# A change to a kernel

A Trainium2 kernel in raw Bass for eight cores. Each change is traced through the code before it is run; then its result is given, and at the end why.

## The inputs

From the reference program:

~~~python
D_MODEL = 1024
BATCH = 8
SEQ = 2048
DEPTH = 1
SSM_WIDTH = D_MODEL // 2
SSM_GROUP = 16
SSM_GROUPS = SSM_WIDTH // SSM_GROUP
SSM_STATE = 64
HEAD_DIM = 64
ATTN_SLOTS = (D_MODEL // 2) // HEAD_DIM
ATTN_PATTERNS = ((128, 1), (512, 4), (2048, 16))
N_PATTERNS = len(ATTN_PATTERNS)
N_Q_HEADS = ATTN_SLOTS * N_PATTERNS
ATTN_WIDTH = ATTN_SLOTS * HEAD_DIM
ROPE_THETA = 500000.0
ROPE_DIM = HEAD_DIM // 4
BAND_BLOCK = 64
N_BRANCHES = 2
EPS = 1e-6
NEG_INF = -1e30
COL_SIZES = (SSM_WIDTH, SSM_WIDTH, N_Q_HEADS * HEAD_DIM, ATTN_WIDTH, ATTN_WIDTH, ATTN_WIDTH, N_BRANCHES * D_MODEL)
IN_WIDTH = int(sum(COL_SIZES))
SPLITS = tuple(int(s) for s in np.cumsum(COL_SIZES)[:-1])
def setup_inputs(seed: int = 0) -> dict:
    key = jax.random.key(seed)
    ks = jax.random.split(key, 20)
    f32 = jnp.float32
    G, P, H = SSM_GROUPS, SSM_STATE, SSM_GROUP
    nrm = lambda k, shape, scale: jax.random.normal(k, shape, f32) * scale
    x = jax.random.normal(ks[0], (BATCH, SEQ, D_MODEL), f32)
    norm_w = 1.0 + nrm(ks[1], (DEPTH, D_MODEL), 0.02)
    w_in = nrm(ks[2], (DEPTH, D_MODEL, IN_WIDTH), D_MODEL ** -0.5)
    b_gate = nrm(ks[3], (DEPTH, N_BRANCHES * D_MODEL), 0.02)
    q_norm_w = 1.0 + nrm(ks[4], (DEPTH, HEAD_DIM), 0.02)
    k_norm_w = 1.0 + nrm(ks[5], (DEPTH, HEAD_DIM), 0.02)
    ssm_lam_re = -0.5 + nrm(ks[6], (DEPTH, 2, G, P), 0.01)
    ssm_lam_im = jnp.pi * jnp.arange(P, dtype=f32)[None, None, None, :] + nrm(ks[7], (DEPTH, 2, G, P), 0.01)
    ssm_log_dt = jax.random.uniform(ks[8], (DEPTH, 2, G), f32, math.log(1e-3), math.log(1e-1))
    ssm_b_re = nrm(ks[9], (DEPTH, 2, G, P, H), (2.0 * H) ** -0.5)
    ssm_b_im = nrm(ks[10], (DEPTH, 2, G, P, H), (2.0 * H) ** -0.5)
    ssm_c_re = nrm(ks[11], (DEPTH, 2, G, H, P), (P / 2.0) ** -0.5)
    ssm_c_im = nrm(ks[12], (DEPTH, 2, G, H, P), (P / 2.0) ** -0.5)
    ssm_d = 1.0 + nrm(ks[13], (DEPTH, SSM_WIDTH), 0.1)
    w_glu = nrm(ks[14], (DEPTH, SSM_WIDTH, 2 * SSM_WIDTH), SSM_WIDTH ** -0.5)
    b_glu = nrm(ks[15], (DEPTH, 2 * SSM_WIDTH), 0.02)
    w_proj_ssm = nrm(ks[16], (DEPTH, SSM_WIDTH, D_MODEL), SSM_WIDTH ** -0.5)
    w_proj_attn = nrm(ks[17], (DEPTH, ATTN_WIDTH, D_MODEL), ATTN_WIDTH ** -0.5)
    w_out = nrm(ks[18], (DEPTH, D_MODEL, D_MODEL), D_MODEL ** -0.5)
    return {"x": x, "norm_w": norm_w, "w_in": w_in, "b_gate": b_gate,
            "q_norm_w": q_norm_w, "k_norm_w": k_norm_w,
            "ssm_lam_re": ssm_lam_re, "ssm_lam_im": ssm_lam_im, "ssm_log_dt": ssm_log_dt,
            "ssm_b_re": ssm_b_re, "ssm_b_im": ssm_b_im, "ssm_c_re": ssm_c_re, "ssm_c_im": ssm_c_im,
            "ssm_d": ssm_d, "w_glu": w_glu, "b_glu": b_glu,
            "w_proj_ssm": w_proj_ssm, "w_proj_attn": w_proj_attn, "w_out": w_out}
~~~

## The kernel

This version passes the check below. Parts that the changes do not touch are left out, as marked.

~~~python
import math
import numpy as np
import ml_dtypes
import concourse.bass as bass
import concourse.mybir as mybir
from concourse.bass_utils import run_bass_kernel_spmd
F32 = mybir.dt.float32
BF16 = mybir.dt.bfloat16
I32 = mybir.dt.int32
AF = mybir.ActivationFunctionType
ALU = mybir.AluOpType
AX = mybir.AxisListType
L = 2048
D = 1024
EPS = 1e-6
NCORES = 8
GELU = AF.Gelu_apprx_tanh
TWO_PI = 2 * math.pi
def host_consts():
    c = {}
    ident = np.eye(128, dtype=np.float32)
    c["c_ident"] = ident.astype(ml_dtypes.bfloat16)
    c["c_jdent"] = np.ascontiguousarray(ident[:, ::-1]).astype(ml_dtypes.bfloat16)
    c["c_identf"] = ident.copy()
    k = np.arange(128)[:, None]
    q = np.arange(256)[None, :]
    band = (np.abs((q - 64) - k) <= 64).astype(np.float32)
    edge = [band[:, 192:256], band[:, 64:192], band[:, 0:64]]
    masks = [band[:, 192:256], band[:, 64:256], band, band, band[:, 0:192], band[:, 0:64]] + edge + edge + [band[:, 64:192]]
    c["c_band"] = np.concatenate(masks, axis=1).astype(ml_dtypes.bfloat16)
    inv = 500000.0 ** (-np.arange(0, 16, 2, dtype=np.float32) / 16.0)
    pos = np.arange(L, dtype=np.float32)
    ang = pos[:, None] * inv[None, :]
    cos = np.cos(ang).astype(np.float32)
    sin = np.sin(ang).astype(np.float32)
    cc = np.concatenate([cos, cos], axis=1).reshape(16, 128, 16).transpose(1, 0, 2)
    ss = np.concatenate([-sin, sin], axis=1).reshape(16, 128, 16).transpose(1, 0, 2)
    c["c_rope"] = np.ascontiguousarray(np.stack([cc, np.concatenate([ss[:, :, 8:], ss[:, :, :8]], axis=2)], axis=2))
    tau = np.zeros((128, 17, 2, 16), np.float32)
    for j in range(9):
        tau[:, j, 0], tau[:, j, 1] = j, 8 - j
    for i in range(8):
        tau[:, 9 + i, 0], tau[:, 9 + i, 1] = 7 - i, i
    c["c_tau"] = tau.reshape(128, 17, 32)
    return c
CONST_SPECS = [("c_ident", [128, 128], BF16), ("c_jdent", [128, 128], BF16), ("c_identf", [128, 128], F32),
               ("c_band", [128, 1664], BF16), ("c_rope", [128, 16, 2, 16], F32),
               ("c_tau", [128, 17, 32], F32)]
IN_SPECS = [("x", [L, D]), ("norm_w", [D]), ("w_in", [D, 6144]), ("b_gate", [2048]), ("q_norm_w", [64]),
            ("k_norm_w", [64]), ("ssm_lam_re", [2, 32, 64]), ("ssm_lam_im", [2, 32, 64]), ("ssm_log_dt", [2, 32]),
            ("ssm_b_re", [2, 32, 64, 16]), ("ssm_b_im", [2, 32, 64, 16]), ("ssm_c_re", [2, 32, 16, 64]),
            ("ssm_c_im", [2, 32, 16, 64]), ("ssm_d", [512]), ("w_glu", [512, 1024]), ("b_glu", [1024]),
            ("w_proj_ssm", [512, 1024]), ("w_proj_attn", [512, 1024]), ("w_out", [D, D])]
def key_tokens(o, j):
    if o == 0:
        return 128 * j, 1
    if o == 1:
        return 512 * (j % 4) + j // 4, 4
    return j, 16
def attention_groups():
    out = [("C", i) for i in range(4)]
    for qb in range(4):
        out += [(kind, qb) for kind in ("A", "B", "E", "F")]
    return out
def score_tiles(kind, i):
    if kind == "C":
        return [(2, r, r, 16, 128, 128 * (r - 4 * i)) for r in range(4 * i, 4 * i + 4)]
    if kind in "AB":
        js = ((4 * i - 1, 0), (4 * i, 64), (4 * i + 1, 256)) if kind == "A" else (
            (4 * i + 2, 0), (4 * i + 3, 256), (4 * i + 4, 448))
        out = []
        for j, col in js:
            lo, hi = max(128 * j - 64, 512 * i), min(128 * j + 192, 512 * i + 512)
            if 0 <= j <= 15:
                out.append((0, j, lo, 1, hi - lo, col))
        return out
    out = []
    for k, r in enumerate((0, 1) if kind == "E" else (2, 3)):
        for j, q0, n, col in ((i - 1, 0, 64, 0), (i, 0, 128, 64), (i + 1, 64, 64, 192)):
            if 0 <= j <= 3:
                out.append((1, 4 * r + j, 4 * (128 * i + q0) + r, 4, n, 256 * k + col))
    return out
def score_cols(kind, i, t):
    if kind in "EF":
        return t.rearrange("p h (k n) -> p h k n", k=2)[:, :, :, 64 if i == 0 else 0:192 if i == 3 else 256]
    if kind == "A":
        return t[:, :, 64 if i == 0 else 0:512]
    if kind == "B":
        return t[:, :, 0:448 if i == 3 else 512]
    return t
GLIST = attention_groups()
NG = 20
NP = 16
def early_ring():
    out = [("u", n) for n in range(16)] + [("ut", n) for n in range(16)]
    for q in range(4):
        out += [("zb", 4 * q + v) for v in range(4)] + [("bex", 4 * q + v) for v in range(4)]
    for n in range(16):
        out += [("sf", n), ("sb", n)]
    return out
def late_ring():
    out = []
    for blk, tbs in ((0, (1, 2)), (1, (0, 3))):
        for gb in range(8):
            out += [("yf", 8 * blk + gb), ("yb", 8 * blk + gb)]
        for i in range(8):
            out.append(("gelu", 8 * blk + i))
        for k in range(2):
            for v in range(4):
                out += [(kind, 8 * blk + 4 * k + v) for kind in ("glu_h1", "glu_sg", "glu_sz")]
    for tb in range(4):
        for n in range(8):
            out += [(kind, 8 * tb + n) for kind in ("mix_m1", "mix_m2", "mix_ga", "mix_gb")]
        out += [("mix_res", 8 * tb + i) for i in range(8)]
    return out
EARLY = early_ring()
LATE = late_ring()
EBANK = {key: m % 8 for m, key in enumerate(EARLY)}
LBANK = {key: m % 8 for m, key in enumerate(LATE)}
GLU_TB = (1, 2, 0, 3)
class Names:
    pass
def build():
    nc = bass.Bass("TRN2", target_bir_lowering=False, dynamic_dma_scratch_size=4096)
    T, A, V, G, Y = nc.tensor, nc.scalar, nc.vector, nc.gpsimd, nc.sync
    dr = {}
    for name, shape in IN_SPECS:
        dr[name] = nc.dram_tensor(name, shape, F32, kind="ExternalInput").ap()
    for name, shape, dt in CONST_SPECS:
        dr[name] = nc.dram_tensor(name, shape, dt, kind="ExternalInput").ap()
    out_d = nc.dram_tensor("out", [L, D], F32, kind="ExternalOutput").ap()
    vtok_d = [nc.dram_tensor("vtok%d" % i, [L, 128], BF16).ap() for i in range(4)]
    szb_d = nc.dram_tensor("szb_d", [4, 128, L], BF16).ap()
    ut_d = nc.dram_tensor("ut_d", [128, 8192], BF16).ap()
    kall_d = nc.dram_tensor("kall_d", [16, 32, 15, 16], BF16).ap()
    wa_d = [nc.dram_tensor("wa_d%d" % i, [128, 8, 5, 128], BF16).ap() for i in range(1, 4)]
    wza_d = nc.dram_tensor("wza_d", [128, 8, 512], BF16).ap()
    wg_d = [nc.dram_tensor("wg_d%d" % i, [128, 8, 512], BF16).ap() for i in range(4)]
    wglu_d = nc.dram_tensor("wglu_d", [128, 4, 1024], BF16).ap()
    wps_d = nc.dram_tensor("wps_d", [128, 4, 1024], BF16).ap()
    wpa_d = nc.dram_tensor("wpa_d", [128, 4, 1024], BF16).ap()
    wo_d = nc.dram_tensor("wo_d", [128, 8, 1024], BF16).ap()
    sems = {}
    def S(name):
        if name not in sems:
            sems[name] = nc.semaphore(name).__enter__()
        return sems[name]
    M = Names()
    psum = nc.psum_tensor("ps", [128, 8, 512], F32).__enter__()
    ps = [psum[:, i, :] for i in range(8)]
    def sb(name, at, shape, dt):
        return nc.alloc_sbuf_tensor_at(name, shape, dt, offset=at)
    at = 4224
    M.ident = sb("s_ident", at, [128, 128], BF16)
    M.jdent = sb("s_jdent", at + 256, [128, 128], BF16)
    M.identf = sb("s_identf", at + 512, [128, 128], F32)
    M.band = sb("s_band", at + 1024, [128, 1664], BF16)
    M.rope = sb("s_rope", at + 4352, [128, 16, 2, 16], F32)
    M.wqkb = sb("wqkb", at + 6400, [128, 8, 64], BF16)
    M.M8 = sb("M8", at + 7424, [128, 32, 2, 2], F32)
    M.zst = sb("zst", at + 7936, [128, 32, 2], F32)
    M.nst = [sb("nst%d" % i, at + 8192 + 128 * i, [128, 4, 8], F32) for i in range(4)]
    M.stat = sb("stat", at + 8704, [128, 16, 4], F32)
    M.bias = sb("bias", at + 8960, [128, 24], F32)
    M.bgate, M.bglu = M.bias[:, 0:16], M.bias[:, 16:24]
    M.eps = sb("eps", at + 9056, [128, 1], F32)
    M.dT = sb("dT", at + 9088, [16, 32], F32)
    XNT, HB_, QK0, QK1, VA0, VA1 = 13440, 46208, 62592, 78976, 95360, 113792
    WA_, TMP, P2_, PT_, RD_, SX_, CA_, SCAN = 132224, 142464, 154752, 162944, 167040, 169088, 202112, 220544
    M.xnT = sb("xnT", XNT, [128, 8, L], BF16)
    M.HB = [sb("HB%d" % i, HB_ + 4096 * i, [128, L], BF16) for i in range(4)]
    M.QKT = [sb("QKT%d" % i, (QK0, QK1)[i], [128, 4, L], BF16) for i in range(2)]
    M.VA = [sb("VA%d" % i, (VA0, VA1)[i], [128, 3, 16, 192], BF16) for i in range(2)]
    M.WA = sb("WA", WA_, [128, 8, 5, 128], BF16)
    M.sq = [sb("sq%d" % i, TMP + 2048 * i, [128, 8, 64], F32) for i in range(2)]
    M.qn = [sb("qn%d" % i, TMP + 4096 + 1024 * i, [128, 8, 64], BF16) for i in range(2)]
    M.qbf = [sb("qbf%d" % i, TMP + 6144 + 1024 * i, [128, 8, 64], BF16) for i in range(4)]
    M.rp = [sb("rp%d" % i, TMP + 10240 + 1024 * i, [128, 2, 8, 16], F32) for i in range(2)]
    M.P2 = sb("PW", P2_, [128, 2, L], BF16)
    M.PT = [sb("PT%d" % i, a, [128, 2, 512], BF16) for i, a in enumerate((PT_, PT_ + 2048, HB_ + 12288, WA_ + 8192))]
    M.rden = sb("rden", RD_, [128, 512], F32)
    M.SX = sb("SX", SX_, [128, 32, 2, 258], BF16)
    M.CAre = sb("CAre", CA_, [128, 32, 9, 16], BF16)
    M.NCAim = sb("NCAim", CA_ + 9216, [128, 32, 9, 16], BF16)
    M.PRD = [sb("PRD%d" % i, SCAN + 512 * i, [128, 32, 2, 2], F32) for i in range(2)]
    M.SUM = [sb("SUM%d" % i, SCAN + 1024 + 256 * i, [128, 32, 2], F32) for i in range(2)]
    M.NEWR = sb("NEWR", SCAN + 1536, [128, 3, 8, 32, 2], F32)
    M.xin = [sb("xin%d" % i, SX_ + 4096 * i, [128, D], F32) for i in range(4)]
    M.xnb = [sb("xnb%d" % i, SX_ + 16384 + 2048 * i, [128, D], BF16) for i in range(3)]
    M.normw = sb("normw", SX_ + 22528, [128, D], F32)
    M.junk = sb("junk", SX_ + 26624, [128, D], BF16)
    M.Braw = sb("Braw", SX_ + 28672, [128, 2, 32, 16], F32)
    M.U = sb("U", SX_, [128, 2, 32, 8, 16], BF16)
    M.wU = sb("wU", QK1, [128, 8, 512], BF16)
    M.wqk = sb("wqk", QK1 + 8192, [128, 2, 64], F32)
    M.brow = sb("brow", QK1 + 8704, [24, 128], F32)
    M.drow = sb("drow", QK1 + 9216, [32, 16], F32)
    M.ldt = sb("ldt", QK1 + 9280, [16, 2, 2], F32)
    M.Bex = sb("Bex", QK1, [128, 32, 2, 128], BF16)
    M.UT = sb("UT", HB_, [128, 32, 256], BF16)
    M.tau = sb("s_tau", HB_, [128, 17, 32], F32)
    M.pex = sb("pw_ex", HB_ + 2176, [128, 17, 32], F32)
    M.pan = sb("pw_an", HB_ + 4352, [128, 2, 17, 32], F32)
    M.pki = sb("pw_ki", HB_ + 8704, [128, 2, 17, 32], I32)
    M.pkf = sb("pw_kf", HB_ + 8704, [128, 2, 17, 32], F32)
    M.LL = sb("LL", HB_ + 13056, [16, 3, 2, 128], F32)
    M.DT = sb("DT", HB_ + 16128, [128, 32], F32)
    M.wzb = sb("wzb", VA1, [128, 8, 512], BF16)
    M.AR = sb("pwr", VA1 + 8192, [128, 17, 32], F32)
    M.AI = sb("pwi", VA1 + 10368, [128, 17, 32], F32)
    M.NAI = sb("pwn", VA1 + 12544, [128, 9, 32], F32)
    M.ZZ = sb("ZZ", VA1 + 13696, [128, 8, 32], F32)
    M.LRI = sb("LRI", VA1 + 14720, [128, 2, 32], F32)
    M.E1 = sb("E1", VA1 + 14976, [128, 2, 32], F32)
    M.szb = [sb("szb%d" % i, VA1 + 15232 + 1024 * i, [128, 512], BF16) for i in range(3)]
    M.BB = sb("BB", P2_, [128, 2, 32, 16], F32)
    M.CC = sb("CC", P2_ + 4096, [128, 2, 2, 4, 128], F32)
    M.BAq = sb("BAq", P2_ + 4096, [128, 2, 8, 8, 16], BF16)
    M.SC = [sb("SC%d" % i, PT_ + 2048 * i, [128, 4, 8, 16], F32) for i in range(2)]
    M.BBb = sb("BBb", RD_, [128, 2, 32, 16], BF16)
    M.SCG = [sb("SCG%d" % i, SCAN + 2304 * i, [128, 4, 9, 16], F32) for i in range(2)]
    M.CT = sb("CT", SCAN + 4608, [128, 2, 32, 16], F32)
    M.Kall = [sb("Kall%d" % i, HB_ + 4096 + 1920 * i, [16, 4, 15, 16], BF16) for i in range(2)]
    M.Dm = sb("Dm", HB_ + 8192, [16, 32, 16], F32)
    M.Ktmp = [sb("Ktmp%d" % i, HB_ + 10240 + 256 * i, [16, 4, 16], F32) for i in range(2)]
    M.UTr = sb("UTr", QK0, [128, 32, 256], BF16)
    M.Wt = sb("Wt", VA0, [128, 32, 128], BF16)
    M.wglu = sb("wglu", VA0 + 8192, [128, 4, 1024], BF16)
    M.wza = sb("wza", WA_, [128, 8, 512], BF16)
    M.wps = sb("wps", TMP, [128, 4, 1024], BF16)
    M.szr = sb("szr", TMP + 8192, [128, L], BF16)
    M.Ysb = sb("Ysb", QK1, [128, 8, 512], BF16)
    M.YB = sb("YB", QK1 + 8192, [128, 8, 512], BF16)
    M.YH = sb("YH", VA1, [128, 4, L], BF16)
    M.YG = [sb("YG%d" % i, P2_ + 4096 * i, [128, 4, 512], BF16) for i in range(2)]
    M.sgt = [sb("sgt%d" % i, a, [128, 512], F32) for i, a in enumerate((VA1 + 16384, VA0 + 16384))]
    M.szt = [sb("szt%d" % i, a, [128, 512], F32) for i, a in enumerate((WA_ + 8192, RD_))]
    M.wg = [sb("wg%d" % i, SX_ + 8192 * i, [128, 8, 512], BF16) for i in range(4)]
    M.wo = sb("wo", CA_, [128, 8, 1024], BF16)
    M.wpa = sb("wpa", QK0, [128, 4, 1024], BF16)
    M.sga = [sb("sga%d" % i, QK0 + 8192 + 2048 * i, [128, 512], F32) for i in range(2)]
    M.sgb = [sb("sgb%d" % i, QK0 + 12288 + 2048 * i, [128, 512], F32) for i in range(2)]
    M.m1 = [sb("m1%d" % i, PT_ + 2048 * i, [128, 512], F32) for i in range(2)]
    M.mixT = [sb("mixT%d" % i, QK1 + 8192 * i, [128, 8, 512], BF16) for i in range(2)]
    M.xres = [sb("xres%d" % i, VA0 + 4096 * i, [128, D], F32) for i in range(2)]
    xnT, ident, identf = M.xnT, M.ident, M.identf
    VN = [M.VA[i][:].rearrange("p o j (h x) -> p o h j x", h=3)[:, :, 0:3:2] for i in range(2)]
    def mm(out, lhsT, rhs, start, stop):
        return T.matmul(out, lhsT, rhs, start=start, stop=stop, skip_group_check=True)
    def probs(hp, g):
        kind, i = GLIST[g]
        if kind == "C":
            return M.P2[:, :, 512 * i:512 * (i + 1)]
        k = (16 * hp + g - 4) % 3
        return M.PT[3 if k == 2 and hp == 3 else k][:]
    def chans(t, gb):
        c0 = 128 * (gb // 2)
        return t[:, :, c0:c0 + 128].rearrange("p t (g c h) -> p g t c h", g=4, c=2)[:, :, :, gb % 2, :]
    def freed(ring, m):
        kind = ring[m][0]
        return S(kind), sum(key[0] == kind for key in ring[:m + 1])
    def sync_program():
        def load_x(i):
            if i >= 4:
                Y.wait_ge(S("x_nb"), i - 3)
            Y.dma_start(out=M.xin[i % 4][:], in_=dr["x"][128 * i:128 * (i + 1), :]).then_inc(S("d_x%d" % (i % 4)), 16)
        load_x(0)
        Y.dma_start(out=M.normw[:], in_=dr["norm_w"].unsqueeze(0).broadcast_to([128, D])).then_inc(S("d_normw"), 16)
        for i in range(1, 4):
            load_x(i)
        Y.dma_start(out=M.tau[:], in_=dr["c_tau"]).then_inc(S("d_tau"), 16)
        for blk, nm in enumerate(("q_norm_w", "k_norm_w")):
            Y.dma_start(out=M.wqk[:, blk, :], in_=dr[nm].unsqueeze(0).broadcast_to([128, 64])).then_inc(S("d_wqk"), 16)
        Y.dma_start(out=M.rope[:], in_=dr["c_rope"]).then_inc(S("d_rope"), 16)
        for i in range(4, 6):
            load_x(i)
        for ri, nm in enumerate(("ssm_b_re", "ssm_b_im")):
            for d in range(2):
                Y.dma_start(out=M.Braw[:, ri, 16 * d:16 * d + 16, :],
                            in_=dr[nm][d].rearrange("(a b) p h -> (b p) a h", b=2)).then_inc(S("d_braw"), 16)
        for i in range(6, 9):
            load_x(i)
        for ri, nm in enumerate(("ssm_c_re", "ssm_c_im")):
            for d in range(2):
                for half in range(2):
                    Y.dma_start(out=M.CC[:, ri, d, :, 64 * half:64 * half + 64],
                                in_=dr[nm][d].rearrange("(gq g8) h p -> (g8 h) gq p", gq=4)).then_inc(S("d_cc"), 16)
        load_x(9)
        for nm, t in (("c_band", M.band), ("c_jdent", M.jdent)):
            Y.dma_start(out=t[:], in_=dr[nm]).then_inc(S("d_band"), 16)
# ... lines 291 to 309 left out
        def load_WA(hp):
            Y.wait_ge(S("pq"), 16 * hp)
            Y.wait_ge(S("v_mm"), 4 * hp)
            Y.wait_ge(S("c_wa%d" % hp), 80)
            Y.dma_start(out=M.WA[:], in_=wa_d[hp - 1]).then_inc(S("d_waq"), 16)
        v_orders(0)
        load_WA(1)
        for q in range(16):
            Y.wait_ge(S("zb"), q + 1)
            Y.dma_start(out=szb_d[q % 4, :, 512 * (q // 4):512 * (q // 4) + 512], in_=M.szb[q % 3][:]).then_inc(S("d_szb%d" % (q % 3)), 16)
        Y.wait_ge(S("ut"), 16)
# ... lines 321 to 373 left out
    def gpsimd_program():
        def w_in_cols(dst, c0, n, sem):
            G.dma_start(out=dst, in_=dr["w_in"][:, c0:c0 + n].rearrange("(kt p) n -> p kt n", p=128)).then_inc(S(sem), 16)
        def store_WA(hp):
            for blk, c0 in enumerate((1024, 1536, 2048, 2560, 3072)):
                w_in_cols(wa_d[hp - 1][:, :, blk, :], c0 + 128 * hp, 128, "c_wa%d" % hp)
        def rows(dst, name, sem):
            G.dma_start(out=dst, in_=dr[name].rearrange("(kt p) n -> p kt n", p=128)).then_inc(S(sem), 16)
        def load_WA(hp):
            for blk, c0 in enumerate((1024, 1536, 2048, 2560, 3072)):
                w_in_cols(M.WA[:, :, blk, :], c0 + 128 * hp, 128, "d_wa")
        def gt(out, in0, in1, op):
            return G.tensor_tensor(out=out, in0=in0, in1=in1, op=op)
        def gs(out, in0, s1, op0, s2=None, op1=None):
            if op1 is None:
                return G.tensor_scalar(out=out, in0=in0, scalar1=s1, scalar2=None, op0=op0)
            return G.tensor_scalar(out=out, in0=in0, scalar1=s1, scalar2=s2, op0=op0, op1=op1)
        pre = [0]
        def step(ins):
            ins.then_inc(S("gpre"), 1)
            pre[0] += 1
        def after():
            G.wait_ge(S("gpre"), pre[0])
# ... lines 397 to 431 left out
        ZZ, LRI = M.ZZ, M.LRI
# ... lines 433 to 462 left out
        gt(M.BB[:, 1], M.BB[:, 1], tmp2, ALU.add).then_inc(S("bb"), 1)
        G.wait_ge(S("bb"), 2)
        step(G.tensor_copy(out=M.BBb[:], in_=M.BB[:]))
        step(gs(M.NAI[:], M.AI[:, 0:9], -1.0, ALU.mult))
        for lo, hi, j in ((0, 16, 8), (16, 32, 0)):
            step(G.tensor_copy(out=M.M8[:, lo:hi, 0, 0:1], in_=M.AR[:, j, lo:hi].unsqueeze(2)))
            step(G.tensor_copy(out=M.M8[:, lo:hi, 1, 1:2], in_=M.AR[:, j, lo:hi].unsqueeze(2)))
            step(gs(M.M8[:, lo:hi, 0, 1:2], M.AI[:, j, lo:hi].unsqueeze(2), -1.0, ALU.mult))
            step(G.tensor_copy(out=M.M8[:, lo:hi, 1, 0:1], in_=M.AI[:, j, lo:hi].unsqueeze(2)))
        w_in_cols(M.wzb[:], 3584, 512, "d_wzb")
        G.wait_ge(S("ct"), 8)
        after()
        T1, T2 = M.SCG[0][:], M.SCG[1][:]
        for q in range(8):
            gsl = slice(4 * q, 4 * q + 4)
            cre = M.CT[:, 0, gsl, :].unsqueeze(2).broadcast_to([128, 4, 9, 16])
            cim = M.CT[:, 1, gsl, :].unsqueeze(2).broadcast_to([128, 4, 9, 16])
            ar = M.AR[:, 0:9, gsl].rearrange("p j g -> p g j").unsqueeze(3).broadcast_to([128, 4, 9, 16])
            ai = M.AI[:, 0:9, gsl].rearrange("p j g -> p g j").unsqueeze(3).broadcast_to([128, 4, 9, 16])
            nai = M.NAI[:, :, gsl].rearrange("p j g -> p g j").unsqueeze(3).broadcast_to([128, 4, 9, 16])
            step(gt(T1, cre, ar, ALU.mult))
            step(gt(T2, cim, ai, ALU.mult))
            after()
            step(gt(M.CAre[:, gsl], T1, T2, ALU.subtract))
            after()
            step(gt(T1, cre, nai, ALU.mult))
            step(gt(T2, cim, ar, ALU.mult))
            after()
            step(gt(M.NCAim[:, gsl], T1, T2, ALU.subtract))
            after()
            if q in (0, 2, 4):
                store_WA(1 + q // 2)
        G.memset(M.PRD[0][:], 0.0).then_inc(S("gca"), 1)
        G.wait_ge(S("sx0"), 1)
        G.wait_ge(S("sf"), 16)
        G.wait_ge(S("sb"), 16)
        G.wait_ge(S("zst"), 1)
        G.wait_ge(S("gca"), 1)
        prev = M.zst[:]
        for k in range(256):
            if k == 20:
                w_in_cols(wza_d, 512, 512, "c_wza")
            if k == 40:
                rows(wglu_d, "w_glu", "c_wglu")
            if k == 60:
                rows(wps_d, "w_proj_ssm", "c_wps")
            if k == 80:
                rows(wpa_d, "w_proj_attn", "c_wpa")
            if k in (100, 120, 140, 160):
                i = (k - 100) // 20
                w_in_cols(wg_d[i], (4096, 5120, 4608, 5632)[i], 512, "c_wg%d" % i)
            if k == 180:
                rows(wo_d, "w_out", "c_wo")
            b, i = divmod(k, 8)
            prd, tot, new = M.PRD[k % 2], M.SUM[k % 2], M.NEWR[:, b % 3, i]
            if k:
                G.wait_ge(S("scan_x"), k)
            gt(prd[:], M.M8[:], prev.unsqueeze(2).broadcast_to([128, 32, 2, 2]), ALU.mult).then_inc(S("scan_p"), 1)
            G.wait_ge(S("scan_p"), k + 1)
            gt(tot[:], prd[:, :, :, 0], M.SX[:, :, :, 2 + k], ALU.add).then_inc(S("scan_t"), 1)
            G.wait_ge(S("scan_t"), k + 1)
            if i == 0 and b >= 3:
                G.wait_ge(S("conv"), b - 2)
            gt(new, tot[:], prd[:, :, :, 1], ALU.add).then_inc(S("scan_x"), 1)
            prev = new
            if i == 7:
                G.wait_ge(S("scan_x"), k + 1)
                G.tensor_copy(out=M.SX[:, :, :, 2 + 8 * b:10 + 8 * b],
                              in_=M.NEWR[:, b % 3].rearrange("p s g r -> p g r s")).then_inc(S("conv"), 1)
        G.wait_ge(S("c_wo"), 16)
    def tensor_program():
        def x_tile(i):
            T.wait_ge(S("x_nb"), i + 1)
            if i >= 2:
                T.wait_ge(S("x_evA"), i - 1)
                T.wait_ge(S("x_evV"), i - 1)
            for half in range(2):
                pt = ps[4 + 2 * (i % 2) + half]
                for j in range(4):
                    kt = half * 4 + j
                    ins = mm(pt[:, j * 128:(j + 1) * 128], M.xnb[i % 3][:, kt * 128:(kt + 1) * 128], ident[:], True, True)
                ins.then_inc(S("x_tr"), 1)
        def proj(hp, i):
            n = 16 * hp + i
            if i == 0:
                T.wait_ge(S("d_waq"), 16 * hp) if hp else T.wait_ge(S("d_wa"), 80)
            if n >= 2:
                T.wait_ge(S("qn"), n - 1)
            for kt in range(8):
                ins = mm(ps[n % 2][:], xnT[:, kt, 128 * i:128 * (i + 1)], M.WA[:, kt, 0:4, :], kt == 0, kt == 7)
            ins.then_inc(S("pq"), 1)
        def values(hp, i):
            n = 16 * hp + i
            if i % 4 == 0 and n >= 4:
                T.wait_ge(S("v_ev"), n // 4)
            if i == 0:
                T.wait_ge(S("d_waq"), 16 * hp) if hp else T.wait_ge(S("d_wa"), 80)
            for kt in range(8):
                ins = mm(ps[2][:, 128 * (i % 4):128 * (i % 4) + 128], xnT[:, kt, 128 * i:128 * (i + 1)],
                         M.WA[:, kt, 4, :], kt == 0, kt == 7)
            if i % 4 == 3:
                ins.then_inc(S("v_mm"), 1)
        def turn(n):
            T.wait_ge(S("rope"), n + 1)
            if n:
                T.wait_ge(S("qkt"), n)
            for blk in range(4):
                ins = mm(ps[3][:, blk * 128:(blk + 1) * 128],
                         M.qbf[n % 4][:, 2 * blk:2 * blk + 2, :].rearrange("p b d -> p (b d)"), ident[:], True, True)
            ins.then_inc(S("tr"), 1)
        T.wait_ge(S("d_idf"), 16)
        T.wait_ge(S("d_ll"), 32)
        T.wait_ge(S("dt_exp"), 1)
        for ri in range(3):
            for d in range(2):
                c0 = 32 * ri + 16 * d
                ins = T.transpose(ps[0][:, c0:c0 + 16], M.LL[:, ri, d, :], identf[0:16, 0:16])
        ins.then_inc(S("ll_tr"), 1)
        T.wait_ge(S("d_bias"), 48)
        T.transpose(ps[1][:, 0:24], M.brow[:], identf[0:24, 0:24])
        T.transpose(ps[1][0:16, 32:64], M.drow[:], identf[0:32, 0:32]).then_inc(S("bias_tr"), 1)
        T.wait_ge(S("d_id"), 16)
        x_tile(0)
        T.wait_ge(S("lri"), 1)
        T.wait_ge(S("dt"), 1)
        T.wait_ge(S("bias"), 1)
        for i in range(1, 19):
            if i < 16:
                x_tile(i)
            if i - 1 < 16:
                T.wait_ge(S("x_evA"), i)
                T.wait_ge(S("x_evV"), i)
                proj(0, i - 1)
                values(0, i - 1)
            if i >= 3:
                turn(i - 3)
            if i == 17:
                T.wait_ge(S("d_cc"), 128)
                for ri in range(2):
                    for d in range(2):
                        for gq in range(4):
                            ins = T.transpose(ps[4 + 2 * ri + d][:, 128 * gq:128 * gq + 128], M.CC[:, ri, d, gq, :], identf[:])
                        ins.then_inc(S("cc_tr"), 1)
        T.wait_ge(S("d_wu"), 16)
        T.wait_ge(S("qn"), 16)
        T.wait_ge(S("v_ev"), 4)
        T.wait_ge(S("qkt"), 16)
        for m, (kind, n) in enumerate(EARLY):
            pt = ps[m % 8]
            if m >= 8:
                T.wait_ge(*freed(EARLY, m - 8))
            elif m == 4:
                T.wait_ge(S("ct"), 8)
            if kind == "u":
                c0 = 1024 * (n // 8) + n % 8
                for kt in range(8):
                    ins = mm(pt[:], xnT[:, kt, c0:c0 + 1017:8], M.wU[:, kt, :], kt == 0, kt == 7)
                ins.then_inc(S("u_mm"), 1)
            elif kind == "ut":
                if n == 0:
                    T.wait_ge(S("u"), 16)
                for k in range(4):
                    g, ct = 2 * n + k // 2, k % 2
                    ins = mm(pt[:, k * 128:(k + 1) * 128], M.U[:, ct, g].rearrange("p s h -> p (s h)"), ident[:], True, True)
                ins.then_inc(S("ut_mm"), 1)
            elif kind == "zb":
                if n == 0:
                    T.wait_ge(S("d_wzb"), 16)
                tb, v = n // 4, n % 4
                for kt in range(8):
                    ins = mm(pt[:], M.wzb[:, kt, v * 128:(v + 1) * 128], xnT[:, kt, 512 * tb:512 * (tb + 1)], kt == 0, kt == 7)
                ins.then_inc(S("zb_mm"), 1)
            elif kind == "bex":
                q, g2 = n // 4, 2 * (n % 4)
                if n % 4 == 0:
                    T.wait_ge(S("ba"), 2 * (q + 1))
                for k in range(4):
                    ins = mm(pt[:, k * 128:(k + 1) * 128], M.BAq[:, k % 2, g2 + k // 2].rearrange("p s h -> p (s h)"),
                             ident[:], True, True)
                ins.then_inc(S("ba_tr"), 1)
            else:
                d = 0 if kind == "sf" else 1
                if n == 0 and d == 0:
                    T.wait_ge(S("bex"), 16)
                    T.wait_ge(S("ut"), 16)
                for ri in range(2):
                    for gp in range(2):
                        ins = mm(pt[64 * gp:64 * gp + 64, ri * 256:(ri + 1) * 256],
                                 M.Bex[:, 16 * d + n, ri, 64 * gp:64 * gp + 64], M.UT[:, 2 * n + gp, :], True, True)
                ins.then_inc(S("s_mm"), 1)
        T.wait_ge(S("sf"), 16)
        T.wait_ge(S("sb"), 16)
        T.wait_ge(S("gca"), 1)
        T.wait_ge(S("d_band"), 32)
        def scores(hp, g):
            kind, i = GLIST[g]
            if 20 * hp + g:
                T.wait_ge(S("exp"), 20 * hp + g)
            qk = M.QKT[hp % 2]
            for o, j, q0, qstep, n, col in score_tiles(kind, i):
                st, stp = key_tokens(o, j)
                for hh in range(2):
                    ins = mm(ps[4 + hh][:, col:col + n], qk[64 * hh:64 * hh + 64, 3, st:st + 127 * stp + 1:stp],
                             qk[64 * hh:64 * hh + 64, o, q0:q0 + (n - 1) * qstep + 1:qstep], True, True)
            ins.then_inc(S("s_full"), 1)
        def products(hp, g):
            kind, qb = GLIST[g]
            va = M.VA[hp % 2]
            T.wait_ge(S("mask"), 20 * hp + g + 1)
            if kind == "A":
                if 4 * hp + qb:
                    T.wait_ge(S("fin"), 2 * (4 * hp + qb))
                if qb == 0:
                    T.wait_ge(S("d_vin"), 256 * (hp + 1))
            for hh in range(2):
                acc = ps[6 + hh]
                if kind == "A":
                    for r in range(16):
                        mm(acc[:, r:r + 497:16], va[:, 2, r, 64 * hh:64 * hh + 128],
                           M.P2[:, hh, 128 * r + 32 * qb:128 * r + 32 * qb + 32], r == 0, False)
                tiles = score_tiles(kind, qb)
                for gi, (o, j, q0, qstep, n, col) in enumerate(tiles):
                    a0 = q0 - 512 * qb
                    ins = mm(acc[:, a0:a0 + (n - 1) * qstep + 1:qstep], va[:, o, j, 64 * hh:64 * hh + 128],
                             probs(hp, g)[:, hh, col:col + n], False, kind == "F" and gi == len(tiles) - 1)
            ins.then_inc(S("pv"), 1)
        def k_group(u):
            if u >= 2:
                T.wait_ge(S("kall"), u - 1)
            rows = slice(64 * (u % 2), 64 * (u % 2) + 64)
            for gl in range(4):
                g2 = 4 * (u // 2) + gl
                for d in range(2):
                    o_ = ps[6 + u % 2][32 * d:32 * d + 16, gl * 128:(gl + 1) * 128]
                    for k, ca in enumerate((M.CAre, M.NCAim)):
                        ins = mm(o_, M.BBb[rows, k, 16 * d + g2, :],
                                 ca[rows, 16 * d + g2, d:d + 8, :].rearrange("p j h -> p (j h)"), k == 0, k == 1)
            ins.then_inc(S("k_mm"), 1)
        for hp in range(4):
            for t in range(NG + 1):
                if t < NG:
                    scores(hp, t)
                if hp < 3:
                    if t < 4:
                        for i in range(4 * t, 4 * t + 4):
                            values(hp + 1, i)
                    if t < 16:
                        proj(hp + 1, t)
                    if 2 <= t < 18:
                        turn(16 * (hp + 1) + t - 2)
                if hp == 0 and t < 4:
                    k_group(2 * t)
                    k_group(2 * t + 1)
                if hp == 0 and t == 6:
                    T.wait_ge(S("kall"), 8)
                if t >= 1 and GLIST[t - 1][0] == "B":
                    products(hp, t - 2)
                if t >= 1 and GLIST[t - 1][0] in "BEF":
                    products(hp, t - 1)
        T.wait_ge(S("fin"), 32)
        T.wait_ge(S("qkt"), 64)
        T.wait_ge(S("d_utr"), 16)
        T.wait_ge(S("d_wt"), 128)
        for m, (kind, n) in enumerate(LATE):
            pt = ps[m % 8]
            if m >= 8:
                T.wait_ge(*freed(LATE, m - 8))
            if kind in ("yf", "yb"):
                blk, gb = n // 8, n % 8
                if kind == "yf" and gb == 0:
                    T.wait_ge(S("conv"), 24 if blk == 0 else 32)
                gp = gb % 2
                rows = slice(64 * gp, 64 * gp + 64)
                for gl in range(4):
                    g2 = 4 * (gb // 2) + gl
                    o_ = pt[:, gl * 128:(gl + 1) * 128]
                    segs = [(0, 128, 64)] if blk == 0 else [(0, 64, 0), (64, 128, 192)]
                    d = 0 if kind == "yf" else 1
                    for lo, hi, c0 in segs:
                        if d == 0:
                            mm(o_[lo:hi], M.UTr[:, 2 * g2 + gp, c0:c0 + hi - lo], M.Wt[:, 2 * g2 + gp, :], True, False)
                        for k, ca in enumerate((M.CAre, M.NCAim)):
                            ins = mm(o_[lo:hi], M.SX[rows, 16 * d + g2, k, c0 + 1:c0 + 1 + hi - lo],
                                     ca[rows, 16 * d + g2, 1 - d:9 - d, :].rearrange("p j h -> p (j h)"),
                                     d == 1 and k == 0, k == 1)
                if kind == "yb":
                    ins.then_inc(S("y_mm"), 1)
                else:
                    ins.then_inc(S("yf_mm"), 1)
            elif kind == "gelu":
                blk, k, cht = n // 8, (n % 8) // 4, n % 4
                if n % 8 == 0:
                    T.wait_ge(S("yf"), 8 * (blk + 1))
                    T.wait_ge(S("yb"), 8 * (blk + 1))
                for t in range(8):
                    chs = slice(cht * 128, (cht + 1) * 128)
                    mm(pt[:, t:t + 505:8], M.Ysb[:, t, chs], ident[:, 64 * k:64 * k + 64], True, False)
                    ins = mm(pt[:, t:t + 505:8], M.YB[:, t, chs], M.jdent[:, 64 * k:64 * k + 64], False, True)
                ins.then_inc(S("yt_mm"), 1)
            elif kind in ("glu_h1", "glu_sg", "glu_sz"):
                k, v = n // 4, n % 4
                tsl = slice(512 * GLU_TB[k], 512 * GLU_TB[k] + 512)
                if n == 0 and kind == "glu_h1":
                    T.wait_ge(S("d_wglu"), 16)
                    T.wait_ge(S("d_wza"), 16)
                if v == 0 and kind == "glu_h1":
                    T.wait_ge(S("gelu"), 4 * (k + 1))
                if kind == "glu_sz":
                    for kt in range(8):
                        ins = mm(pt[:], M.wza[:, kt, v * 128:(v + 1) * 128], xnT[:, kt, tsl], kt == 0, kt == 7)
                else:
                    c0 = (0 if kind == "glu_h1" else 512) + 128 * v
                    for kt in range(4):
                        ins = mm(pt[:], M.wglu[:, kt, c0:c0 + 128], M.YG[k % 2][:, kt, :], kt == 0, kt == 3)
                ins.then_inc(S("glu_mm"), 1)
            elif kind == "mix_res":
                tb, il, half = n // 8, (n % 8) // 2, n % 2
                if n % 8 == 0:
                    T.wait_ge(S("mix_sum"), 8 * (tb + 1))
                    T.wait_ge(S("d_wo"), 16)
                for k in range(8):
                    ins = mm(pt[:], M.mixT[tb % 2][:, k, il * 128:(il + 1) * 128],
                             M.wo[:, k, half * 512:(half + 1) * 512], k == 0, k == 7)
                ins.then_inc(S("res_mm"), 1)
            else:
                tb, k = n // 8, n % 8
                tsl, nsl = slice(512 * tb, 512 * tb + 512), slice(128 * k, 128 * k + 128)
                if kind == "mix_m1":
                    if n == 0:
                        T.wait_ge(S("d_wps"), 16)
                    if k == 0:
                        T.wait_ge(S("glu_hat"), 4 * (GLU_TB.index(tb) + 1))
                    for kt in range(4):
                        ins = mm(pt[:], M.wps[:, kt, nsl], M.YH[:, kt, tsl], kt == 0, kt == 3)
                elif kind == "mix_m2":
                    if n == 0:
                        T.wait_ge(S("d_wpa"), 16)
                        T.wait_ge(S("hbz"), 4)
                    for kt in range(4):
                        ins = mm(pt[:], M.wpa[:, kt, nsl], M.HB[kt][:, tsl], kt == 0, kt == 3)
                else:
                    wi = (0 if kind == "mix_ga" else 2) + k // 4
                    if tb == 0 and k % 4 == 0:
                        T.wait_ge(S("d_wg%d" % wi), 16)
                    for kt in range(8):
                        c0 = 128 * (k % 4)
                        ins = mm(pt[:], M.wg[wi][:, kt, c0:c0 + 128], xnT[:, kt, tsl], kt == 0, kt == 7)
                ins.then_inc(S("mix_mm"), 1)
    def scalar_program():
        def x_square(i):
            A.wait_ge(S("d_x%d" % (i % 4)), 16 * (i // 4 + 1))
            if i:
                A.wait_ge(S("x_sq"), i)
            A.activation(out=M.junk[:], in_=M.xin[i % 4][:], func=AF.Square, accum_out=M.stat[:, i, 0:1]).then_inc(S("x_sq"), 1)
            A.wait_ge(S("x_sq"), i + 1)
            A.activation(out=M.stat[:, i, 1:2], in_=M.stat[:, i, 0:1], func=AF.Ln, scale=1.0 / D,
                         bias=M.eps[:]).then_inc(S("x_ln"), 1)
            A.wait_ge(S("x_ln"), i + 1)
            A.activation(out=M.stat[:, i, 3:4], in_=M.stat[:, i, 1:2], func=AF.Exp, scale=-0.5).then_inc(S("x_rstd"), 1)
        def x_evac(i):
            A.wait_ge(S("x_tr"), 2 * i + 1)
            A.activation(out=xnT[:, 0:4, 128 * i:128 * (i + 1)], in_=ps[4 + 2 * (i % 2)][:].rearrange("p (a n) -> p a n", a=4),
                         func=AF.Copy).then_inc(S("x_evA"), 1)
        def square(n):
            A.wait_ge(S("pq"), n + 1)
            if n >= 2:
                A.wait_ge(S("nst_red"), n - 1)
            A.activation(out=M.sq[n % 2][:], in_=ps[n % 2][:].rearrange("p (b d) -> p b d", b=8),
                         func=AF.Square).then_inc(S("sq"), 1)
        def rstd(n):
            A.wait_ge(S("nst_red"), n + 1)
            A.activation(out=M.nst[n % 4][:, 1, :], in_=M.nst[n % 4][:, 0, :], func=AF.Ln, scale=1.0 / 64,
                         bias=M.eps[:]).then_inc(S("nst_ln"), 1)
            A.wait_ge(S("nst_ln"), n + 1)
            if n >= 4:
                A.wait_ge(S("qn"), n - 3)
            A.activation(out=M.nst[n % 4][:, 3, :], in_=M.nst[n % 4][:, 1, :], func=AF.Exp, scale=-0.5).then_inc(S("nst_rs"), 1)
        def qk_evac(n):
            hp, i = divmod(n, 16)
            A.wait_ge(S("tr"), n + 1)
            A.activation(out=M.QKT[hp % 2][:, :, 128 * i:128 * (i + 1)], in_=ps[3][:].rearrange("p (b n) -> p b n", b=4),
                         func=AF.Copy).then_inc(S("qkt"), 1)
        def v_evac(n):
            hp, q = divmod(n, 4)
            A.wait_ge(S("v_mm"), n + 1)
            if q == 0 and hp < 2:
                A.wait_ge(S("va_two" if hp else "va_one"), 1)
            A.activation(out=VN[hp % 2][:, 0, :, 4 * q:4 * q + 4, :].rearrange("p h j d -> p j h d"),
                         in_=ps[2][:].rearrange("p (j h d) -> p j h d", j=4, h=2), func=AF.Copy).then_inc(S("v_ev"), 1)
# ... lines 852 to 899 left out
        for m, (kind, n) in enumerate(EARLY):
# ... lines 901 to 905 left out
            elif kind == "ut":
# ... lines 907 to 910 left out
                A.activation(out=M.UT[:, 2 * n:2 * n + 2, :].rearrange("p g c -> p (g c)"), in_=pt[:],
                             func=AF.Copy).then_inc(S("ut"), 1)
            elif kind == "zb":
                A.wait_ge(S("zb_mm"), n + 1)
                if n >= 3:
                    A.wait_ge(S("d_szb%d" % (n % 3)), 16 * (n // 3))
                A.activation(out=M.szb[n % 3][:], in_=pt[:], func=AF.Silu).then_inc(S("zb"), 1)
            elif kind == "bex":
                A.wait_ge(S("ba_tr"), n + 1)
                A.activation(out=M.Bex[:, 2 * n:2 * n + 2].rearrange("p g r q -> p (g r q)"), in_=pt[:],
                             func=AF.Copy).then_inc(S("bex"), 1)
            elif kind == "sf":
                A.wait_ge(S("s_mm"), 2 * n + 1)
# ... lines 924 to 930 left out
        def denominators(a):
            hp, qb = divmod(a, 4)
            A.wait_ge(S("pv"), 16 * hp + 4 * qb + 4)
            if a:
                A.wait_ge(S("fin"), 2 * a)
            else:
                A.wait_ge(S("k_mm"), 8)
            A.activation(out=M.rden[0:64, :], in_=ps[6][64:128, :], func=AF.Ln).then_inc(S("lden"), 1)
            A.activation(out=M.rden[64:128, :], in_=ps[7][0:64, :], func=AF.Ln).then_inc(S("lden"), 1)
            A.wait_ge(S("lden"), 2 * a + 2)
            A.activation(out=M.rden[:], in_=M.rden[:], func=AF.Exp, scale=-1.0).then_inc(S("rden"), 1)
# ... lines 942 to 1009 left out
        def tt(out, in0, in1, op):
            return V.tensor_tensor(out=out, in0=in0, in1=in1, op=op)
        def x_norm(i):
            V.wait_ge(S("x_rstd"), i + 1)
            if i >= 3:
                V.wait_ge(S("x_tr"), 2 * (i - 2))
            V.scalar_tensor_tensor(out=M.xnb[i % 3][:], in0=M.xin[i % 4][:], scalar=M.stat[:, i, 3:4],
                                   in1=M.normw[:], op0=ALU.mult, op1=ALU.mult).then_inc(S("x_nb"), 1)
        def x_evac(i):
            V.wait_ge(S("x_tr"), 2 * i + 2)
            V.tensor_copy(out=xnT[:, 4:8, 128 * i:128 * (i + 1)],
                          in_=ps[5 + 2 * (i % 2)][:].rearrange("p (a n) -> p a n", a=4)).then_inc(S("x_evV"), 1)
        def mean_square(n):
            V.wait_ge(S("sq"), n + 1)
            if n >= 4:
                V.wait_ge(S("nst_ln"), n - 3)
            V.tensor_reduce(out=M.nst[n % 4][:, 0, :], in_=M.sq[n % 2][:], op=ALU.add, axis=AX.X).then_inc(S("nst_red"), 1)
# ... lines 1027 to 1203 left out
_CACHE = {}
# ... lines 1205 to 1227 left out
~~~

## The check

Each version is built for the chip and then run in the instruction-level simulator with its race detector on. The run must end, and the outputs must be finite and agree with the reference within bounds. A version can fail by a data race, a semaphore race, a deadlock, NaN or inf, wrong values, a read of memory that it has not written, or a refusal by the build. The simulator fills memory that was never written with NaN and refuses most reads of bytes that still belong to an earlier tile.

## Change 1, to the kernel above

~~~diff
--- before.py
+++ after.py
@@ -93,10 +93,10 @@
 NP = 16
 def early_ring():
     out = [("u", n) for n in range(16)] + [("ut", n) for n in range(16)]
-    for q in range(4):
-        out += [("zb", 4 * q + v) for v in range(4)] + [("bex", 4 * q + v) for v in range(4)]
+    out += [("bex", n) for n in range(16)]
     for n in range(16):
         out += [("sf", n), ("sb", n)]
+    out += [("zb", n) for n in range(16)]
     return out
 def late_ring():
     out = []
@@ -650,6 +650,7 @@
                         ins = mm(pt[64 * gp:64 * gp + 64, ri * 256:(ri + 1) * 256],
                                  M.Bex[:, 16 * d + n, ri, 64 * gp:64 * gp + 64], M.UT[:, 2 * n + gp, :], True, True)
                 ins.then_inc(S("s_mm"), 1)
+        T.wait_ge(S("zb"), 16)
         T.wait_ge(S("sf"), 16)
         T.wait_ge(S("sb"), 16)
         T.wait_ge(S("gca"), 1)
~~~

### Trace

1. Hunk 1, `early_ring()`: the four blocks of `zb` and `bex` are split. The order becomes u 16, ut 16, bex 16, the sf/sb pairs (32), then zb 16. `EARLY`, `EBANK`, the PSUM bank m%8 of each entry and the `freed` counts change with it. Hunk 2: `T.wait_ge(S("zb"), 16)` is added after the tensor loop, before the waits on `sf`, `sb` and `gca`.

2. Ring arithmetic. The total stays 96. u is m 0–15, ut 16–31, bex 32–47, sf n is 48+2n, sb n is 49+2n, zb n is 80+n. All tables derive from the same list, so `EBANK` and `ps[m % 8]` agree. At m=32, `freed(EARLY, 24)` gives ("ut", 9), the ninth ut, in bank 0. At m=48 it gives ("bex", 9). At m=49 it is entry 41, ("bex", 10). At m=80 it is entry 72, sf 12, giving ("sf", 13). At m=95 it is entry 87, zb 7, giving ("zb", 8). Each wait names the evacuation of the entry last in that bank, and each kind still appears in ascending n.

3. Do the last banks get reused before evacuation? The last eight entries are zb 8–15 in banks 0–7. Afterwards `scores` writes ps[4], ps[5] and `proj` writes ps[0]. Waiting on sf and sb alone would not cover zb 8–15; the added `T.wait_ge(S("zb"), 16)` does, since `.then_inc(S("zb"), 1)` sits on the Silu that reads the bank. The Trainium skill's PSUM page wants the guard per bank and on the engine instruction; both hold.

4. Does bex without zb between starve or cycle? At n=0, 4, 8, 12 PE waits `ba` ≥ 2, 4, 6, 8. BAq is a single 4096-byte buffer, so its builder presumably needs `ba_tr` of the previous quarter; PE issues these four before the next `ba` wait. No zb increment is involved in the printed lines. Where Vector builds BAq inside its order is left out, so a build keyed to a zb entry cannot be excluded here.

5. Bex (QK1, 16384 bytes) covers wU. The bex evacuation waits `ba_tr`, whose matmuls follow every u matmul; the Trainium skill's TensorE page states that matmuls complete in program order. wU is therefore finished. sf at n=0 waits `bex` 16 and `ut` 16, both reachable before any zb.

6. Sync queue: the szb loop waits `zb` q+1, then `S("ut")` 16 follows. All of this now starts after sf/sb. Does any early producer need something issued behind it? `load_WA(1)`, `d_band` and `d_cc` are issued ahead of it. zb itself needs `d_wzb` (gpsimd, issued before the CA loop) and, from n=3, `d_szb%d` of 16*(n//3): zb 3 needs szb 0 stored, which needs only zb ≥ 1. No cycle. The UT store now comes later; overwriters of UT (Kall, Dm, Ktmp, PT[2], the HB tiles) need its completion in either order. `k_evac` is left out.

7. Pool scan: it waits sf 16 and sb 16 and may now run while zb is in progress. It touches SX, M8, PRD, SUM and NEWR. zb touches wzb and szb at VA1 (113792–132096), and xnT. SX starts at 169088 and SCAN at 220544, so these are disjoint. Its DMAs go to DRAM scratch.

8. VA1 reuse is the main risk: could VA[1] be written while zb still reads wzb or szb is being stored? PE's `values(1, ...)` follows the zb wait. The Scalar `v_evac` for hp=1 needs that and `va_two`. The writer of `va_two` is left out. It overlays szb, which DMAs read; no compute order alone covers a DMA, so a race-free original needs completion of the szb stores, and those require `zb` 16. Such a wait stays valid. Only its placement, ahead of an sb evacuation, could turn into a cycle, and no printed line shows that.

9. Scalar's branches each wait on their own `_mm` count: zb_mm n+1, ba_tr n+1, s_mm 2n+1. `s_mm` counts sf n as 2n+1 and sb n as 2n+2, unchanged. Silu results and szb_d destinations, by n, are unchanged too.

10. Weighing: no printed line gives a fault. The riskiest new access is the reuse of banks 0–7 after zb 8–15, closed by `T.wait_ge(S("zb"), 16)`. The residual risk is a deadlock through Vector's unseen order, ahead of a race on VA1. The forecast is a pass.

Verdict before the run: it passes the check (chance of passing: 82 in 100).

### Result

The version passed the check. It also gave the right result on a Trainium2 chip.

## Why change 1 passed

A near version failed with a data race:

~~~text
PsumBankConflict: PSUM bank conflict (core 0): PE WRITE(ps) and the earlier Activation READ(ps) both use PSUM bank 4, partitions 0-31, and nothing orders them: the earlier instruction is Activation instruction #230 and engine PE is only synchronized with Activation instructions through #225.
Prior Instruction I-9408 : ACT Activation out=[dt.bfloat16@szb0_125_set:[[512, 128], [1, 512]]] in=[dt.float32@ps_set+2048:[[4096, 128], [1, 512]], 0, 1, 0] func=ActivationFunctionType.Silu  update:S[zb]++1
[cut]
~~~

From that version to this one:

~~~diff
--- before.py
+++ after.py
@@ -651,4 +651,5 @@
                                  M.Bex[:, 16 * d + n, ri, 64 * gp:64 * gp + 64], M.UT[:, 2 * n + gp, :], True, True)
                 ins.then_inc(S("s_mm"), 1)
+        T.wait_ge(S("zb"), 16)
         T.wait_ge(S("sf"), 16)
         T.wait_ge(S("sb"), 16)
~~~

The change makes `zb` the last sixteen entries of `EARLY`, so entries 88 to 95, zb 8 to zb 15, are the last users of banks 0 to 7. Inside the ring each bank is handed on by `freed(EARLY, m - 8)`; after the loop no such wait exists. `scores(0, 0)` skips its `exp` wait because `20 * hp + g` is 0, and it writes `ps[4 + hh]`, banks 4 and 5. The waits on `sf` and `sb` cover entries only up to 79. The line that keeps these banks right is `T.wait_ge(S("zb"), 16)`.

The near version differs by that line alone. Its message names a PE write and an Activation read of bank 4 by a `Silu` with `update:S[zb]++1`, from `ps_set+2048`, into `szb0`. Bank 4 in the last round is entry 92, zb 12, and 12 % 3 = 0 matches `szb0`. PE's last Scalar wait inside the loop, at m = 95, covers zb entries only through zb 7. The PE instruction is not printed; likely it is the first matmul of `scores(0, 0)`.

The deciding rule is in the PSUM page: engines must be guarded by bank and quadrant. In the kernel before the change, sf and sb closed the ring, so their final counts covered every bank.

The trace in hindsight. Step 3 decided it: it took zb 8 to 15 as the last users of banks 0 to 7 and named the added wait. Step 7's list of what the scan touches omits `M.zst`, which lies outside VA1 and xnT.

Steps 4, 6 and 8 left doubts on omitted lines: Vector's placement of the BAq build, `k_evac`, and the writer behind `va_two`. The pass settles in the simulator that these neither deadlock nor race as reported; the chip run gave the right result. Step 4's "presumably" and step 8's statement on the szb stores are guesses, not shown by printed lines.

To carry over. When a PSUM ring is reordered so that a different kind of entry comes last, check that the code after the ring waits for the evacuation of that kind up to its final count before it writes those banks.
